# A change to a kernel

A Trainium2 kernel in Tile. Each change is traced through the code before it is run; then its result is given, and at the end why.

## The inputs

From the reference program:

~~~python
D_MODEL = 1024
BATCH = 1
SEQ = 1024
DEPTH = 2
GRID_W = 64
CTX_LEN = 256
EPS = 1e-6
N_MOD = 6
RET_HEADS = 4
RET_DK = 128
RET_DV = 128
RET_CHUNK = 128
ROPE_BASE = 10000.0
FNET_GROUPS = 4
FNET_CH = 128
DN_HEADS = 4
DN_DK = 128
DN_DV = 128
DN_CHUNK = 64
DN_CONV = 3
SGU_GROUPS = 4
SGU_CH = 128
SGU_CHUNK = 128
MOE_GROUPS = 4
MOE_EXP_PER_GROUP = 8
MOE_EXPERTS = MOE_GROUPS * MOE_EXP_PER_GROUP
MOE_TOP_K = 2
MOE_HIDDEN = 512
MOE_BLOCK = 128
RET_QK = RET_HEADS * RET_DK
RET_V = RET_HEADS * RET_DV
FNET_W = FNET_GROUPS * FNET_CH
E_K = RET_QK
E_V = 2 * RET_QK
E_G = 2 * RET_QK + RET_V
E_F = 2 * RET_QK + 2 * RET_V
EVEN_IN = E_F + FNET_W
EVEN_MIX = RET_V + FNET_W
DN_QK = DN_HEADS * DN_DK
DN_V = DN_HEADS * DN_DV
SGU_W = SGU_GROUPS * SGU_CH
O_K = DN_QK
O_V = 2 * DN_QK
O_Z = 2 * DN_QK + DN_V
O_A = O_Z + DN_V
O_U = O_A + 4 * DN_HEADS
O_S = O_U + SGU_W
ODD_IN = O_S + SGU_W
ODD_MIX = DN_V + SGU_W
kernel_name = 'hybrid_prefix_diffusion_block'
F32 = jnp.float32
~~~

The reference program's inputs, by name, type and shape:

~~~text
x: float32 [1, 1024, 1024]
c: float32 [1, 1024]
ctx: float32 [1, 256, 1024]
c_ctx: float32 [1024]
norm1_w: float32 [2, 1024]
norm2_w: float32 [2, 1024]
ada_w: float32 [2, 1024, 6144]
ada_b: float32 [2, 6144]
even_w_in: float32 [1, 1024, 2560]
ret_decay_logit: float32 [1, 2, 4]
ret_gn_w: float32 [1, 512]
even_w_out: float32 [1, 1024, 1024]
odd_w_in: float32 [1, 1024, 3088]
dn_conv_w: float32 [1, 3, 1536]
dn_a_log: float32 [1, 2, 4]
dn_dt_bias: float32 [1, 2, 4]
dn_norm_w: float32 [1, 128]
sgu_w: float32 [1, 4, 128, 128]
sgu_b: float32 [1, 4, 128]
odd_w_out: float32 [1, 1024, 1024]
router_g_w: float32 [2, 1024, 4]
router_g_b: float32 [2, 4]
router_e_w: float32 [2, 1024, 32]
router_e_b: float32 [2, 32]
moe_w_gate: float32 [2, 32, 1024, 512]
moe_w_up: float32 [2, 32, 1024, 512]
moe_w_down: float32 [2, 32, 512, 1024]
final_norm_w: float32 [1024]
~~~

## The kernel

This version passes the check below. Parts that the changes do not touch are left out, as marked.

~~~python
import math
from contextlib import ExitStack
import numpy as np
import concourse.bass as bass
import concourse.tile as tile
from concourse import mybir
F32 = mybir.dt.float32
F32R = mybir.dt.float32r
BF16 = mybir.dt.bfloat16
F16 = mybir.dt.float16
I32 = mybir.dt.int32
AF = mybir.ActivationFunctionType
OP = mybir.AluOpType
AX = mybir.AxisListType
PSUM = bass.MemoryType.PSUM
DRAM = bass.MemoryType.DRAM
P = 128
D = 1024
KD = D // P
NCTX = 256
NLAT = 1024
# ... lines 22 to 28 stand in the diff
    t = np.arange(NLAT)
    inv = np.power(np.float32(10000.0), -(np.arange(32, dtype=np.float32)) / np.float32(32)).astype(np.float32)
    row = (t // 64).astype(np.float32)
    col = (t % 64).astype(np.float32)
    ang = np.concatenate([row[:, None] * inv, col[:, None] * inv], -1).astype(np.float32).astype(np.float64)
    cs, sn = np.cos(ang).T.astype(np.float32), np.sin(ang).T.astype(np.float32)
# ... lines 35 to 68 left out
    tv = [list(range(10)), [n - 2 for n in ORDER1] + [0, 0]]
# ... lines 70 to 72 left out
class Lane:
    def __init__(self, gens, n):
        self.wait, self.live, self.n = list(gens), [], n
    def run(self, times):
        for _ in range(times):
            while self.wait and len(self.live) < self.n:
                self.live.append(self.wait.pop(0))
            if not self.live:
                return
            self.live = [g for g in self.live if (g() if callable(g) else next(g, 0) is None)]
class Emit:
# ... lines 84 to 86 left out
    def copy_act(self, out, in_, scale=1.0):
        self.nc.scalar.activation(out, in_, AF.Copy, scale=scale)
    def rsqrt(self, pool, x, n, name, scale=1.0, eps=EPS):
# ... lines 90 to 95 left out
        v.tensor_scalar(out=xe, in0=x, scalar1=scale, scalar2=eps, op0=OP.mult, op1=OP.add)
# ... lines 97 to 106 left out
    def split(self, pool, raw, shape, name, after=None):
        hi = pool.tile(shape, F32R, name=name + "h", tag=name + "h")
        lo = pool.tile(shape, F32R, name=name + "l", tag=name + "l")
        a = self.nc.scalar.activation(hi, raw, AF.Copy)
        b = self.nc.vector.tensor_tensor(out=lo, in0=raw, in1=hi.bitcast(F32), op=OP.subtract)
# ... lines 112 to 117 left out
        m(ps, lhsT=lh, rhs=rh, start=start, stop=False)
        m(ps, lhsT=lh, rhs=rl, start=False, stop=False)
        m(ps, lhsT=ll, rhs=rh, start=False, stop=stop)
    def run(self, upto=99):
        tc, nc = self.tc, self.nc
        with ExitStack() as st:
            self.cst = st.enter_context(tc.tile_pool(name="cst", bufs=1))
            self.dr = st.enter_context(tc.tile_pool(name="dr", bufs=1, space=DRAM))
            self.rt = st.enter_context(tc.tile_pool(name="rt", bufs=1))
            self.consts()
            self.ada_setup()
            self.xs = [self.t["ctx"][0, 0:128], self.t["ctx"][0, 128:256]] + [self.t["x"][0, i * 128:(i + 1) * 128] for i in range(8)]
            self.rawn = 2112
            self.tags = {"op": ("op", 2), "lg": ("lg", 1)}
            with tc.tile_pool(name="raw", bufs=4, reuse_waits="tile") as self.raw:
                self.layer0_a()
                if upto <= 1:
                    return
                self.layer0_b()
                if upto <= 2:
                    self.nc.sync.dma_start(self.dbg["x1"], self.x1_d)
                    self.nc.sync.dma_start(self.dbg["h2"], self.h2_d)
                    self.nc.sync.dma_start(self.dbg["lgt"], self.lgt)
                    return
                self.layer1_pre()
                self.moe(0, 0, self.layer1_ws)
            self.raw = self.wring
            self.layer1()
            self.moe(1, 2)
            self.wst.close()
    def consts(self):
        nc, t = self.nc, self.t
        self.ident = self.cst.tile([P, P], F32, name="ident")
        nc.sync.dma_start(self.ident, t["k_ident"])
        self.id16 = self.cst.tile([P, P], F16, name="id16")
        nc.vector.tensor_copy(self.id16, self.ident)
        self.one = self.cst.tile([P, 1], F32, name="one1")
        nc.vector.memset(self.one, 1.0)
        self.rq = self.cst.tile([P, 8, 4], F32, name="rq")
        self.idm = self.cst.tile([P, P], F16, name="idm")
        nc.vector.tensor_scalar(out=self.idm, in0=self.ident, scalar1=-4096.0, scalar2=None, op0=OP.mult)
    def ada_setup(self):
        nc, t, c = self.nc, self.t, self.cst
# ... lines 161 to 176 left out
    def ada_steps(self, layer, blk, pool, ps):
        nc, t = self.nc, self.t
        box = {}
        def step(k):
            w = self.raw.tile([P, self.rawn], F32, name="raw", tag="raw")[:, 0:2048]
            nc.sync.dma_start(w, t["ada_w"][layer, k * P:(k + 1) * P, blk * 2048:(blk + 1) * 2048])
            if k == 0:
                acc = box["a"] = ps.tile([P, 512], F32, name="adaps", tag="ada", bufs=1)
                b = pool.tile([4, 512], F32, name="adab", tag="adab", bufs=1)
                nc.sync.dma_start(b, t["ada_b"][layer, blk * 2048:(blk + 1) * 2048].rearrange("(j c) -> j c", j=4))
# ... lines 187 to 202 left out
            S, A, nw = [(self.Sc, self.Ac, self.n1c), (self.S2c, None, None), (None, self.A2c, self.n2c)][blk]
            for i in range(2):
                if S is not None:
                    nc.vector.tensor_copy(col(S[:, layer, i]), tv[:, :, 2 * blk:2 * blk + 2, i])
                if A is not None:
                    j = 2 if blk == 0 else 0
                    nc.vector.scalar_tensor_tensor(out=col(A[:, layer, i]), in0=tv[:, :, j:j + 2, i], scalar=1.0, in1=col(nw[:, layer]), op0=OP.add, op1=OP.mult)
            if blk > 0:
                for j in range(4):
                    c0 = blk * 2048 + j * 512
                    nc.gpsimd.dma_start(self.mods[layer][:, c0:c0 + 512], row[32 * j:32 * j + 2, :])
        return [lambda k=k: step(k) for k in range(KD)]
    def bcast(self, pool, src, name, bufs=None):
# ... lines 216 to 218 left out
    def mod_row(self, layer, which, i):
        return self.mods[layer][which:which + 1, i * D:(i + 1) * D]
    def mod_scale(self, pool, layer, w, which, i, name):
        a = self.bcast(pool, self.mod_row(layer, which, i), name)
# ... lines 223 to 227 left out
    def transpose_in(self, ps, x, xt):
        nc = self.nc
        for half in range(2):
# ... lines 231 to 233 left out
            nc.scalar.activation(xt[:, half * 4:half * 4 + 4, :], tp, AF.Copy)
    def norm_T(self, wk, ps, x):
# ... lines 236 to 239 left out
        r = self.rsqrt(wk, ss, 1, "nr", scale=1.0 / D)
# ... lines 241 to 244 left out
    def modulate(self, layer, i, hT, xt):
# ... lines 246 to 248 left out
        hi, lo = [h[:, :, o:o + P] for h in hT[b]]
        for k in range(KD):
            nc.vector.tensor_scalar(out=xt[:, k], in0=xt[:, k], scalar1=self.Ac[:, layer, w, k:k + 1],
                                    scalar2=self.Sc[:, layer, w, k:k + 1], op0=OP.mult, op1=OP.add)
        nc.scalar.activation(hi, xt, AF.Copy)
# ... lines 254 to 257 left out
    def wpiece(self, pool, W, c0, n=2):
        nc = self.nc
        raw = self.raw.tile([P, self.rawn], F32, name="raw", tag="raw")[:, 0:KD * n * P].rearrange("p (k c) -> p k c", k=KD)
        nc.sync.dma_start(raw, W[:, c0:c0 + n * P].rearrange("(k p) c -> p k c", p=P))
        for m in range(n):
            yield self.split(pool, raw[:, :, m * P:(m + 1) * P], [P, KD, P], "w")
    def layer0_a(self):
# ... lines 265 to 271 left out
        W = t["even_w_in"][0]
        pool = lambda s, **k: s.enter_context(tc.tile_pool(reuse_waits="tile", **k))
        with ExitStack() as st:
            self.hst = ExitStack()
            h01 = pool(self.hst, name="hT", bufs=1)
            self.ada_begin(pool(st, name="ada", bufs=1))
            h2 = pool(st, name="hT2", bufs=1)
            hT = [tuple((h2 if b == 2 else h01).tile([P, KD, n], F32R, name=f"hT{x}{b}") for x in "hl") for b, (t0, n) in enumerate(BLKS)]
            f = lambda a: a.rearrange("p k n -> p (k n)").rearrange("p (i k n) -> p i k n", k=4, n=512)
            h0, h1 = [[f(x) for x in hT[b]] for b in range(2)]
            self.wo_at = {1: [x[:, 0] for x in h0], 0: [x[:, 0] for x in h1], 3: [x[:, 1] for x in h1]}
            wsp = pool(st, name="w", bufs=3)
            sg = pool(st, name="sg", bufs=2)
            ps = pool(st, name="ips", bufs=1, space=PSUM)
            bg = []
            with ExitStack() as s2:
# ... lines 288 to 295 left out
                def wv_half(h):
                    raw = self.raw.tile([P, self.rawn], F32, name="raw", tag="raw")[:, 0:2048].rearrange("p (k c) -> p k c", k=KD)
                    nc.sync.dma_start(raw, W[:, 1024 + h * 256:1280 + h * 256].rearrange("(k p) c -> p k c", p=P))
                    c = slice(h * 256, h * 256 + 256)
                    nc.scalar.activation(wvh[:, :, c], raw, AF.Copy)
                    nc.vector.tensor_tensor(out=wvl[:, :, c], in0=raw, in1=wvh[:, :, c].bitcast(F32), op=OP.subtract)
                xt = {}
                for i, f in enumerate(self.ada_steps(0, 0, sg, ps)):
# ... lines 304 to 308 left out
                self.modulate(0, 0, hT, xt.pop(0))
                wv_half(1)
                xt[2] = self.norm_T(wk, ps, xload(2))
                self.modulate(0, 1, hT, xt.pop(1))
                for blk in ((0, 1), (0, 2), (1, 0), (1, 1), (1, 2)):
                    bg += self.ada_steps(*blk, sg, ps)
                for i in range(10):
                    if i + 3 < 10:
                        xt[i + 3] = self.norm_T(wk, ps, xload(i + 3))
                    if i + 2 < 10:
                        self.modulate(0, i + 2, hT, xt.pop(i + 2))
                    b, o = self.place(i)
                    acc = ps.tile([P, 512], F32, name="acc", tag="acc", bufs=4)
                    for c in (slice(0, 256), slice(256, 512)) if i == 0 else (slice(0, 512),):
                        for k in range(KD):
                            self.mm3(acc[:, c], hT[b][0][:, k, o:o + P], hT[b][1][:, k, o:o + P], wvh[:, k, c], wvl[:, k, c], k == 0, k == KD - 1)
# ... lines 325 to 330 left out
    def inproj0(self, st, hT, W, wsp, sg, ps, bg, pool):
# ... lines 332 to 349 left out
        self.wo, self.wsc = {}, [self.gw[:, h:h + 1] for h in range(4)] + [None] * 4
        units = [(s, b) for s in range(14) for b in range(3)] + [(s, b) for b in range(3) for s in (14, 15)]
        w = {}
        for u, (s, b) in enumerate(units):
            what, ch = seq[s]
            t0, n = BLKS[b]
            if b == 0:
# ... lines 357 to 361 left out
                if what == "q" and ch == 0:
                    ret = self.ret_begin(ps)
                if ch % 2 == 0:
                    pieces = self.wpiece(wsp, W, cols[what] + ch * P)
                w[s] = next(pieces)
                if what == "f":
                    ft[ch] = fp.tile([P, NTOK], F32, name="ft", tag="ft")
            wh, wl = w[s]
            acc = ps.tile([P, 512], F32, name="acc", tag="acc", bufs=4)
            for k in range(KD):
                self.mm3(acc[:, 0:n], wh[:, k, :], wl[:, k, :], hT[b][0][:, k, :], hT[b][1][:, k, :], k == 0, k == KD - 1)
            if what == "f":
                nc.scalar.activation(ft[ch][:, t0:t0 + n], acc[:, 0:n], AF.Copy)
            else:
                self.evac0(what, ch, b, t0, n, acc, sg, rope)
            if bg and (b or s % 2):
                bg.pop(0)()
            if ret:
                ret.pop(0)()
            if s == 15 and b < 2:
                self.wo.update(self.load_wout(None, t["even_w_out"][0], self.wsc, [(1,), (0, 3)][b], self.wo_at))
            if b == 2:
                for f in ch_todo.pop(s, []):
# ... lines 385 to 387 left out
    def evac0(self, what, ch, b, t0, n, acc, sg, rope):
        nc = self.nc
        e = sg.tile([P, 512], F32, name="e", tag="e")
        dst = {"q": self.qT_d, "k": self.kT_d, "g": self.gT_d}[what]
        if what in "qk" and b > 0:
            l0 = t0 - NCTX
            a = sg.tile([P, 512], F32, name="ra", tag="ra", bufs=1)
# ... lines 395 to 398 left out
        else:
            nc.scalar.activation(e[:, 0:n], acc[:, 0:n], AF.Silu if what == "g" else AF.Copy)
        nc.gpsimd.dma_start(dst[ch * P:(ch + 1) * P, t0:t0 + n], e[:, 0:n])
    def fnet(self, g, ft, fp, ps, chcs, tok, tokc):
# ... lines 403 to 408 left out
        for c2 in range(5):
# ... lines 410 to 412 left out
            nc.scalar.activation(ac if c2 == 0 else X[:, 2 * c2 - 2:2 * c2, :], p, AF.Copy)
# ... lines 414 to 416 left out
        A, S = OP.add, OP.subtract
# ... lines 418 to 420 left out
        tt(out=Y[:, 4:8], in0=X[:, 0:4], in1=X[:, 4:8], op=S)
        Z = fp.tile([P, 8, 256], F32, name="fx", tag="fx")
        tt(out=Z[:, 0:2], in0=Y[:, 0:2], in1=Y[:, 2:4], op=A)
        tt(out=Z[:, 2:4], in0=Y[:, 0:2], in1=Y[:, 2:4], op=S)
        tt(out=Z[:, 4, re], in0=Y[:, 4, re], in1=Y[:, 6, im], op=A)
        tt(out=Z[:, 4, im], in0=Y[:, 4, im], in1=Y[:, 6, re], op=S)
        tt(out=Z[:, 6, re], in0=Y[:, 4, re], in1=Y[:, 6, im], op=S)
        tt(out=Z[:, 6, im], in0=Y[:, 4, im], in1=Y[:, 6, re], op=A)
        M = ac
        tt(out=M[:, 0], in0=Y[:, 5], in1=Y[:, 7], op=S)
        tt(out=M[:, 1], in0=Y[:, 5], in1=Y[:, 7], op=A)
        tt(out=Z[:, 5, re], in0=M[:, 0, re], in1=M[:, 1, im], op=A)
        tt(out=Z[:, 5, im], in0=M[:, 0, im], in1=M[:, 1, re], op=S)
        tt(out=Z[:, 7, re], in0=M[:, 1, re], in1=M[:, 0, im], op=A)
        tt(out=Z[:, 7, im], in0=M[:, 1, im], in1=M[:, 0, re], op=S)
        G = fp.tile([P, 8, 256], F32, name="fx", tag="fx")
        tt(out=G[:, 0], in0=Z[:, 0], in1=Z[:, 1], op=A)
        tt(out=G[:, 4], in0=Z[:, 0], in1=Z[:, 1], op=S)
        tt(out=G[:, 2, re], in0=Z[:, 2, re], in1=Z[:, 3, im], op=A)
        tt(out=G[:, 2, im], in0=Z[:, 2, im], in1=Z[:, 3, re], op=S)
        tt(out=G[:, 6, re], in0=Z[:, 2, re], in1=Z[:, 3, im], op=S)
# ... lines 442 to 449 left out
        def tokens():
            yT = fp.tile([P, 8, 256], F32, name="fx", tag="fx").rearrange("p a b -> p (a b)")[:, 0:NTOK]
            for q in range(3):
# ... lines 453 to 462 left out
                nc.scalar.activation(o, p[:, 0:n, :], AF.Copy)
            nc.gpsimd.dma_start(self.yT_d[g * P:(g + 1) * P, :], yT)
        return tokens
    def decay_tables(self, pool, tmp):
# ... lines 467 to 470 left out
        nc.scalar.activation(lg, lg, AF.Exp, scale=-1.0)
# ... lines 472 to 482 left out
        nc.scalar.activation(self.gch, lg, AF.Exp, scale=128.0)
        E = tmp.tile([P, 2, 4, P], F32, name="dtab2")
        for d in range(2):
            v.tensor_scalar(out=self.wfb[:, 4 * d:4 * d + 4], in0=lg[:, 4 * d:4 * d + 4], scalar1=pos[:, d:d + 1], scalar2=None, op0=OP.mult)
            for h in range(4):
                nc.scalar.activation(self.rowd[:, d, h], row1[:, d * P:(d + 1) * P], AF.Exp, scale=lg[:, 4 * d + h:4 * d + h + 1])
                nc.scalar.activation(E[:, d, h], dist, AF.Exp, scale=lg[:, 4 * d + h:4 * d + h + 1])
# ... lines 490 to 494 left out
    def ret_begin(self, ps):
        tc, nc = self.tc, self.nc
        self.b0 = ExitStack()
        b0 = self.b0.enter_context(tc.tile_pool(name="b0", bufs=1, side="right", reuse_waits="tile"))
        self.SB_d = self.dr.tile([10, P, 512], F32, name="SB_d")
        with tc.tile_pool(name="dtp", bufs=1, side="right", reuse_waits="tile") as tmp:
            self.decay_tables(b0, tmp)
        wk = self.wk0 = self.b0.enter_context(tc.tile_pool(name="wk0", bufs=2, side="right", reuse_waits="tile"))
# ... lines 503 to 535 left out
    def layer0_b(self):
        tc, nc, t = self.tc, self.nc, self.t
        pool = lambda s, **k: s.enter_context(tc.tile_pool(reuse_waits="tile", **k))
        with ExitStack() as st:
            b1 = pool(st, name="b1", bufs=1)
# ... lines 541 to 544 left out
            for s in range(12):
                if s < 10:
                    m[s] = self.ret_chunk(wk, ps, s)
                if s == 0:
                    wo = {**self.wo, **self.load_wout(b1, t["even_w_out"][0], self.wsc, (2,))}
                    self.mid_setup(0, b1)
                if 0 < s < 11:
                    o[s - 1] = self.outproj(0, wk, ps, s - 1, *m.pop(s - 1), wo)
                if s > 1:
                    self.router(0, wk, ps, s - 2, *o.pop(s - 2))
                    if s - 2 in (2, 5, 7, 9):
                        self.route_part(ps, *{2: (0, 3, "kv"), 5: (3, 3, "kv"), 7: (6, 2, "kv"), 9: (8, 2, "sc")}[s - 2])
        self.b0.close()
        self.hst.close()
    def load_wout(self, pool, W, scales, qs=(1, 0, 3, 2), at={}):
        nc = self.nc
        wo = {}
        for q in qs:
            nh, kh = divmod(q, 2)
            raw = self.raw.tile([P, self.rawn], F32, name="raw", tag="raw")[:, 0:2048].rearrange("p (k c) -> p k c", k=4)
            nc.sync.dma_start(raw, W[kh * 512:(kh + 1) * 512, nh * 512:(nh + 1) * 512].rearrange("(k p) c -> p k c", p=P))
            hi, lo = at.get(q) or [pool.tile([P, 4, 512], F32R, name=f"wo{x}{q}") for x in "hl"]
            if scales[kh * 4] is None:
                nc.scalar.activation(hi, raw, AF.Copy)
                nc.vector.tensor_tensor(out=lo, in0=raw, in1=hi.bitcast(F32), op=OP.subtract)
            else:
                for k in range(4):
                    s = scales[kh * 4 + k]
                    nc.scalar.activation(hi[:, k], raw[:, k], AF.Copy, scale=s)
                    nc.vector.scalar_tensor_tensor(out=lo[:, k], in0=raw[:, k], scalar=s, in1=hi[:, k].bitcast(F32), op0=OP.mult, op1=OP.subtract)
            wo[nh, kh] = (hi, lo)
        return wo
    def mid_setup(self, layer, b1):
        nc, t = self.nc, self.t
        self.modp = b1
        self.x1_d = self.dr.tile([NTOK, D], F32, name=f"x1_d{layer}")
        self.h2_t0 = 2 * layer
        self.h2_d = self.dr.tile([NTOK - 2 * layer * P, D], F32, name=f"h2_d{layer}")
        self.wr = b1.tile([P, KD, 36], F32, name="wr")
        nc.sync.dma_start(self.wr[:, :, 0:4], t["router_g_w"][layer].rearrange("(k p) c -> p k c", p=P))
        nc.sync.dma_start(self.wr[:, :, 4:36], t["router_e_w"][layer].rearrange("(k p) c -> p k c", p=P))
        self.rb = b1.tile([P, 36], F32, name="rb")
        nc.sync.dma_start(self.rb[:, 0:4], t["router_g_b"][layer:layer + 1, :].to_broadcast([P, 4]))
        nc.sync.dma_start(self.rb[:, 4:36], t["router_e_b"][layer:layer + 1, :].to_broadcast([P, 32]))
        self.route_begin(layer, 2 * layer)
        self.modset = self.rset = None
    def ret_chunk(self, wk, ps, n):
# ... lines 592 to 600 left out
        for d, S in ((0, SF), (1, SB)):
            if S is not None:
# ... lines 603 to 606 left out
        sm = wk.tile([P, 4, P], F32, name="sm", tag="sm", bufs=2)
        v.tensor_tensor(out=sm, in0=sc, in1=self.DS, op=OP.mult)
        o = ps.tile([P, 4, P], F32, name="o", tag="o")
        for h in range(4):
            l = [(qd[:, d, h, :], S[:, h, :]) for d, S in ((0, SF), (1, SB)) if S is not None] + [(sm[:, h, :], vv[:, h, :])]
# ... lines 612 to 623 left out
        y = wk.tile([P, 4, P], F32, name="y", tag="sm", bufs=2)
# ... lines 625 to 631 left out
    def mix_split(self, wk, a, b):
# ... lines 633 to 635 left out
        for j, src in ((4, b), (0, a)):
            nc.scalar.activation(mh[:, j:j + 4], src, AF.Copy)
            nc.vector.tensor_tensor(out=ml[:, j:j + 4], in0=src, in1=mh[:, j:j + 4].bitcast(F32), op=OP.subtract)
        return mh, ml
    def outproj(self, layer, wk, ps, n, mh, ml, wo):
        nc = self.nc
        v = nc.vector
        which = 1 if (layer == 0 and n < 2) else 0
        if self.modset != which:
            self.modset = which
            b1 = self.modp
            self.g1 = self.bcast(b1, self.mod_row(layer, which, 2), "g1")
            self.S2 = self.bcast(b1, self.mod_row(layer, which, 3), "S2")
            n2w = self.bcast(wk, self.t["norm2_w"][layer:layer + 1, :], "h2", bufs=1)
            self.A2 = self.mod_scale(b1, layer, n2w, which, 4, "A2")
        x = wk.tile([P, D], F32, name="x", tag="x", bufs=3)
        nc.sync.dma_start(x, self.xs[n])
        ss = wk.tile([P, 1], F32, name="ss", tag="ss")
        for nh in range(2):
            op = ps.tile([P, 512], F32, name="op", tag=self.tags["op"][0], bufs=self.tags["op"][1])
            for i, k in enumerate((4, 5, 6, 7, 0, 1, 2, 3)):
# ... lines 657 to 663 stand in the diff
        h2 = wk.tile([P, D], F32, name="h2", tag="h2", bufs=1)
        nc.scalar.activation(h2, x, AF.Square, accum_out=ss)
        r = self.rsqrt(wk, ss, 1, "n2", scale=1.0 / D)
        v.scalar_tensor_tensor(out=h2, in0=x, scalar=r, in1=self.A2, op0=OP.mult, op1=OP.mult)
        nc.gpsimd.tensor_tensor(out=h2, in0=h2, in1=self.S2, op=OP.add)
        r0 = (n - self.h2_t0) * P
        nc.gpsimd.dma_start(self.h2_d[r0:r0 + P, :], h2)
        return x, r, which
    def router(self, layer, wk, ps, i, x, r, which):
        nc = self.nc
        v = nc.vector
        if self.rset != which:
            self.rset = which
            self.wra, self.rk = self.wr, self.rb
            if layer == 0:
                self.wra, self.rk = self.modp.tile([P, KD, 36], F32, name="wra"), self.modp.tile([P, 36], F32, name="rk")
            lg = ps.tile([P, 36], F32, name="lgk", tag=self.tags["lg"][0], bufs=self.tags["lg"][1])
            for k in range(KD):
                nc.tensor.matmul(lg, lhsT=self.S2c[:, layer, which, k:k + 1].to_broadcast([P, P]), rhs=self.wr[:, k, :], start=(k == 0), stop=(k == KD - 1))
            v.tensor_tensor(out=self.rk, in0=lg, in1=self.rb, op=OP.add)
            v.tensor_tensor(out=self.wra, in0=self.wr, in1=self.A2c[:, layer, which, :, None].to_broadcast([P, KD, 36]), op=OP.mult)
        xT = wk.tile([P, KD, P], F32, name="h2T", tag="h2T", bufs=1)
        for half in range(2):
# ... lines 687 to 689 left out
            nc.scalar.activation(xT[:, half * 4:half * 4 + 4], tp, AF.Copy)
# ... lines 691 to 694 left out
    def chunk_T(self, pool, src, n, tag, bufs=None):
# ... lines 696 to 698 left out
    def flat(self, pool, src, tag, bufs=None):
# ... lines 700 to 702 left out
    def route_begin(self, layer, t0):
# ... lines 704 to 711 left out
        tv = t["k_tokv"][:, 10 * layer:10 * layer + NT]
# ... lines 713 to 716 left out
    def route_part(self, ps, a, n, tag):
# ... lines 718 to 723 left out
        scr = self.raw.tile([P, self.rawn], F32, name="raw", tag="raw")
        at = [0]
        def sm(*sh):
# ... lines 727 to 729 left out
            assert at[0] <= self.rawn
# ... lines 731 to 737 left out
        iota, tri, ones = sm(P), sm(P), sm(P)
# ... lines 739 to 742 left out
        def first_max(x, k, ds):
            m, e, r, o = sm(n), sm(n, k), sm(n), sm(n, k)
# ... lines 745 to 751 left out
        big, li = sm(n, 4, 8), sm(n, 8)
# ... lines 753 to 755 left out
        l2 = sm(n, 8)
# ... lines 757 to 759 left out
        for o in (o1, o2):
            f = sm(n, 4, 8)
            tt(out=f, in0=bc(og[:, :, :, None], n, 4, 8), in1=bc(o[:, :, None, :], n, 4, 8), op=OP.mult)
            oh.append(f.rearrange("p n g e -> p n (g e)"))
        M, C = sm(n, 32), sm(n + 1, 32)
# ... lines 765 to 780 left out
        ov = sm(2, n, 32)
        for k in range(2):
            tt(out=ov[:, k], in0=oh[k], in1=bc(self.tokg[:, tl, k, 0:1], n, 32), op=OP.mult)
        Bs = [sm(P) for _ in range(2 if n == 1 else 3)]
# ... lines 785 to 802 left out
        d, sg, e2, w1 = sm(n, 4), sm(n), sm(n), sm(n)
# ... lines 804 to 807 left out
        red(out=sg, in_=d, op=OP.add, axis=AX.X)
        v.reciprocal(sg, sg)
        ts(out=w1, in0=e2, scalar1=1.0, scalar2=None, op0=OP.add)
        v.reciprocal(w1, w1)
        tt(out=self.tokg[:, tl, 0, 1], in0=w1, in1=sg, op=OP.mult)
# ... lines 813 to 820 left out
    def route_end(self, wk, xp, ps):
# ... lines 822 to 827 left out
        def sm(*sh, dt=F32):
            n[0] += 1
            return xp.tile([P, *sh], dt, name=f"v{n[0]}")
        self.ovi, self.ovl, self.osi, self.ogi = sm(32, dt=I32), sm(2, 20), sm(20, dt=I32), sm(20, dt=I32)
        self.iota = sm(P)
        nc.sync.dma_start(self.iota, self.t["k_iota"])
        nb, ni = sm(32), sm(32, dt=I32)
# ... lines 835 to 839 left out
        cu = [sm(32), sm(32)]
# ... lines 841 to 849 left out
        ej, bj, ob = sm(20), sm(20), sm(20)
# ... lines 851 to 860 left out
        yield
        kb, ki, kr = sm(2 * NT), sm(2 * NT, dt=I32), sm(2 * NT)
# ... lines 863 to 870 left out
        ind = sm(g, 2, 20)
        for q in range(4):
            yield
# ... lines 874 to 891 left out
    def moe(self, layer, t0, tail=None):
# ... lines 893 to 896 left out
        WG, WU, WD = t["moe_w_gate"][layer], t["moe_w_up"][layer], t["moe_w_down"][layer]
        h2 = self.h2_d
        self.y2_d = self.dr.tile([2 * NR, D], F32, name=f"y2_d{layer}")
        with ExitStack() as st:
# ... lines 901 to 913 left out
            nw = [0]
            def load(src):
                nw[0] += 1
                if nw[0] <= NW:
                    w = mw.tile([P, 2048], F32, name="mx", tag="mx", bufs=NW)
                elif nw[0] % 3:
                    w = self.raw.tile([P, self.rawn], F32, name="raw", tag="raw")[:, 0:2048]
# ... lines 921 to 935 left out
            def parts(w):
                for k in range(0, 4, 2):
                    hi, lo = self.split(ms, w[:, k:k + 2], [P, 2, 512], "mw", head.pop() if head else None)
                    for j in range(2):
                        yield k + j, hi[:, j], lo[:, j]
            def rows_T(x):
                xh = wk.tile([P, KD, P], F32R, name="xTh", tag="xTh")
                xl = wk.tile([P, KD, P], F32R, name="xTl", tag="xTl")
                for h in range(2):
# ... lines 945 to 947 left out
                    nc.scalar.activation(xh[:, h * 4:h * 4 + 4], tp, AF.Copy)
# ... lines 949 to 970 left out
            def down(aT, w, gate):
                y = wk.tile([P, D], F32, name="ye", tag="ye", bufs=NY)
                for h in range(2):
# ... lines 974 to 976 left out
                    self.moe_act = nc.scalar.activation(y[:, h * 512:(h + 1) * 512], acc, AF.Copy, scale=gate)
# ... lines 978 to 980 left out
            def ahead(n):
                while todo and len(have) < n:
                    have.append(load(todo.pop(0)))
            def first(e):
                ahead(10)
                w = [have.pop(0) for _ in range(6)]
# ... lines 987 to 1009 left out
    def moe_rest(self, wk, xp, xe, load, halves, gather, scatter, rows_T, gate_up, act, act_T, down):
# ... lines 1011 to 1022 left out
        with ExitStack() as st:
# ... lines 1024 to 1038 left out
    def layer1_pre(self):
        self.wst = ExitStack()
        self.wring = self.wst.enter_context(self.tc.tile_pool(name="wring", bufs=4, side="right", reuse_waits="tile"))
    def layer1_ws(self):
        nc = self.nc
        W = self.t["odd_w_in"][0]
        self.ws = []
        for cols in ([(2576, 264)], [(2840, 248), (2048, 16)]):
            raw = self.raw.tile([P, 2112], F32, name="raw", tag="raw")
            r3 = raw.rearrange("p (k c) -> p k c", k=KD)
# ... lines 1049 to 1052 left out
            hi, lo = [self.wring.tile([P, 2112], F32R, name="wr" + x, tag="raw") for x in "hl"]
            self.after(nc.scalar.activation(hi, raw, AF.Copy), self.moe_act)
            nc.vector.tensor_tensor(out=lo, in0=raw, in1=hi.bitcast(F32), op=OP.subtract)
            self.ws.append([w.rearrange("p (k c) -> p k c", k=KD) for w in (hi, lo)])
    def layer1(self):
# ... lines 1058 to 1068 left out
        self.v_d = dr.tile([NTOK, 512], F32, name="v1_d")
        self.kx_d = dr.tile([10, P, 1024], F32, name="kx_d")
        self.row_d = dr.tile([80, P], F32, name="row_d")
        self.E_d = dr.tile([20, P, 512], F32, name="E_d")
        self.U_d = dr.tile([20, P, 512], F32, name="U_d")
        pool = lambda s, **k: s.enter_context(tc.tile_pool(reuse_waits="tile", **k))
# ... lines 1075 to 1081 stand in the diff
            wo_at = {q: [f(x, q % 2) for x in hT[1 if q < 2 else 2]] for q in range(4)}
            ps = pool(s1, name="ips1", bufs=1, space=PSUM)
            with ExitStack() as st:
                raw = pool(st, name="raw1", bufs=2)
                cp = pool(st, name="cp1", bufs=1)
                sg = pool(st, name="sg1", bufs=2)
                self.abt = cp.tile([P, 10, 16], F32, name="abt")
                with ExitStack() as s2:
                    wk = pool(s2, name="nx1", bufs=2)
                    for i in range(10):
                        xn = self.combine(wk, i)
                        xt = xn.rearrange("p (k c) -> p k c", k=KD)
# ... lines 1094 to 1126 stand in the diff
        x = wk.tile([P, D], F32, name="x", tag="x", bufs=3)
        y = wk.tile([P, 2, D], F32, name="y2", tag="y2")
        r0 = i * P
        nc.sync.dma_start(y, self.y2_d[2 * r0:2 * r0 + 2 * P, :].rearrange("(p k) d -> p k d", k=2))
        if i in (0, 2):
            self.G2 = self.bcast(wk, self.mod_row(0, 1 if i < 2 else 0, 5), "G2")
# ... lines 1133 to 1141 left out
        r = self.rsqrt(wk, ss, 1, "nr", scale=1.0 / D)
        nc.scalar.activation(xn, x, AF.Copy, scale=r)
        return xn
    def inproj_s(self, sg, ps, i, hT):
# ... lines 1146 to 1148 left out
        if i == 1:
            acc = ps.tile([P, 512], F32, name="acc", tag="acc", bufs=3)
            w = self.ws[1]
            for k in range(KD):
                self.mm3(acc[0:16, 0:256], w[0][:, k, 248:264], w[1][:, k, 248:264], hT[0][0][:, k, :], hT[0][1][:, k, :], k == 0, k == KD - 1)
            ac = sg.tile([16, 256], F32, name="ac", tag="e")
            nc.scalar.activation(ac, acc[0:16, 0:256], AF.Copy)
# ... lines 1156 to 1161 left out
        s = sg.tile([P, 512], F32, name="s", tag="e")
        for half, w in enumerate(self.ws):
            acc = ps.tile([P, 512], F32, name="acc", tag="acc", bufs=3)
            for k in range(KD):
                self.mm3(acc[:, 0:264], hT[b][0][:, k, o:o + P], hT[b][1][:, k, o:o + P], w[0][:, k, :], w[1][:, k, :], k == 0, k == KD - 1)
# ... lines 1167 to 1171 left out
    def sgu(self, sg, ps, i, wsT, sb):
        nc = self.nc
        v = nc.vector
        s = self.flat(sg, self.s_d[i * P:(i + 1) * P, :], "e")
        s6 = sg.tile([P, 4, 6], F32, name="s6", tag="s6")
        mv = sg.tile([P, 4, 2], F32, name="mv", tag="mv")
        for g in range(4):
            v.bn_stats(out=s6[:, g, :], in_=s[:, g, :])
            v.bn_aggr(out=mv[:, g, :], in_=s6[:, g, :])
        r = self.rsqrt(sg, mv[:, :, 1], 4, "sr")
        for g in range(4):
            v.tensor_scalar(out=s[:, g, :], in0=s[:, g, :], scalar1=mv[:, g, 0:1], scalar2=r[:, g:g + 1], op0=OP.subtract, op1=OP.mult)
        tp = ps.tile([P, 4, P], F32, name="tp", tag="tp", bufs=2)
        for g in range(4):
# ... lines 1186 to 1192 stand in the diff
        cw = cp.tile([P, 12, 3], F32, name="cw")
        for j in range(3):
# ... lines 1195 to 1201 stand in the diff
        nc.sync.dma_start(lf, t["k_lvl"])
        v.tensor_copy(self.lv0, lf[:, 0:256].rearrange("p (d c) -> p d c", d=2))
        v.tensor_copy(self.lvc, lf[:, 256:1024].rearrange("p (l d c) -> p l d c", l=6, d=2))
        wsT = cp.tile([P, 4, P], F32, name="wsT")
        wsr = sg.tile([P, 4, P], F32, name="e", tag="e")
        nc.sync.dma_start(wsr, t["sgu_w"][0].rearrange("g p q -> p g q"))
# ... lines 1208 to 1210 left out
        nc.scalar.activation(wsT, tp, AF.Copy)
        sb = cp.tile([P, 4, P], F32, name="sb")
        nc.sync.dma_start(sb, t["sgu_b"].rearrange("a g p -> a (g p)").to_broadcast([P, 512]).rearrange("q (g p) -> q g p", g=4))
        self.dn_gates(cp, gp, ps)
        order = (0, 1, 9, 2, 8, 3, 7, 4, 6, 5)
        decay = Lane([lambda n=n: self.dn_decay(dp, n) for n in order], 1)
        def pieces():
            for c0 in (512, 1024, 0, 1536, 2064):
                for ch in range(4):
                    r = raw.tile([P, KD, P], F32, name="raw1", tag="raw1")
                    nc.sync.dma_start(r, W[:, c0 + ch * P:c0 + ch * P + P].rearrange("(k p) c -> p k c", p=P))
                    w = self.wring.tile([P, 2112], F32R, name="wr", tag="raw")[:, 0:2048].rearrange("p (s k c) -> p s k c", s=2, k=KD)
                    nc.scalar.activation(w[:, 0], r, AF.Copy)
                    v.tensor_tensor(out=w[:, 1], in0=r, in1=w[:, 0].bitcast(F32), op=OP.subtract)
                    yield w
        it = pieces()
        w = {}
        names = [(what, ch) for what in "kvqzu" for ch in range(4)]
        units = [(s, b) for s in range(18) for b in range(3) if b or s < 8] + [(s, b) for b in (1, 2) for s in (18, 19)]
        prep = None
        for s, b in units:
            if s not in w:
                w[s] = next(it)
            what, ch = names[s]
            conv = {"k": 4, "v": 8, "q": 0}.get(what)
            if (what, ch, b) == ("v", 0, 0):
                gst.close()
                pp = pool(pst, name="pp1", bufs=1)
# ... lines 1239 to 1251 stand in the diff
                self.mm3(acc[:, 0:n], w[s][:, 0, k, :], w[s][:, 1, k, :], hT[b][0][:, k, :], hT[b][1][:, k, :], k == 0, k == KD - 1)
            if conv is None:
                e = sg.tile([P, 512], F32, name="e", tag="e")
                nc.scalar.activation(e, acc, AF.Silu if what == "z" else AF.Gelu)
                nc.gpsimd.dma_start((self.zT_d if what == "z" else self.uT_d)[ch * P:(ch + 1) * P, t0:t0 + n], e)
            else:
                self.conv1(sg, ps, what, ch, b, n, conv, cw, acc)
            if what == "k":
                decay.run(1)
            elif what in "vq":
# ... lines 1262 to 1272 stand in the diff
        L = NCTX if b == 0 else NLAT
        if b < 2:
            self.xr = sg.tile([P, NLAT + 2], F32, name="xr", tag="xr")
            v.memset(self.xr[:, 0:1], 0.0)
            v.memset(self.xr[:, L + 1:L + 2], 0.0)
        xr = self.xr
        o = 1 + (512 if b == 2 else 0)
        nc.scalar.activation(xr[:, o:o + n], acc[:, 0:n], AF.Copy)
        if b == 1:
# ... lines 1282 to 1288 stand in the diff
        g0 = 0 if b == 0 else NCTX
        if what == "v":
            for j in range(0, L // P, 4):
                m = min(4, L // P - j)
                tp = ps.tile([P, 4, P], F32, name="tp", tag="tp", bufs=2)
                for q in range(m):
                    nc.tensor.transpose(tp[:, q, :], y[:, (j + q) * P:(j + q + 1) * P], self.ident)
                e = sg.tile([P, 4, P], F32, name="e", tag="e")
                nc.scalar.activation(e[:, 0:m], tp[:, 0:m], AF.Copy)
                t0 = g0 + j * P
                nc.gpsimd.dma_start(self.v_d[t0:t0 + m * P, ch * P:(ch + 1) * P].rearrange("(m p) c -> p m c", p=P), e[:, 0:m])
        else:
            nc.gpsimd.dma_start((self.kT_d if what == "k" else self.qT_d)[ch * P:(ch + 1) * P, g0:g0 + L], y)
        if what == "q":
            nc.scalar.activation(xr[:, 0:L], y, AF.Square)
            p = ps.tile([P, 8], F32, name="qn", tag="tp", bufs=2)
            for m in range(8):
                nc.tensor.matmul(p[:, m:m + 1], lhsT=xr[:, m * P:(m + 1) * P], rhs=self.one, start=True, stop=True)
            v.tensor_copy(self.rq[:, :, ch], p)
            if ch == 3:
                rq = self.rq.rearrange("p m h -> p (m h)")
                v.tensor_copy(rq, self.rsqrt(sg, rq, 32, "qr"))
    def dn_gates(self, cp, gp, ps):
# ... lines 1312 to 1327 left out
        self.beta, self.G, self.eg, self.et, self.el, self.neg = [T(n, rt) for n in ("dbeta", "dG", "deg", "det", "del", "dneg")]
# ... lines 1329 to 1333 left out
        nc.scalar.activation(u, u, AF.Exp, scale=-1.0)
        nc.scalar.activation(self.beta, self.abt[:, :, 8:16], AF.Exp, scale=-1.0)
# ... lines 1336 to 1339 left out
        v.tensor_scalar(out=self.beta, in0=self.beta, scalar1=1.0, scalar2=None, op0=OP.add)
        v.reciprocal(self.beta, self.beta)
# ... lines 1342 to 1374 left out
    def dn_prep(self, pp, ps, n):
        nc = self.nc
        v = nc.vector
        b4 = lambda a: a[:, :, None].to_broadcast([P, 4, P])
# ... lines 1379 to 1388 left out
        v.tensor_tensor(out=kx[:, 1], in0=tp, in1=b4(r), op=OP.mult)
        yield
# ... lines 1391 to 1393 left out
        nc.scalar.activation(kx[:, 0], tp, AF.Copy)
        nc.gpsimd.dma_start(self.kx_d[n], kx.rearrange("p s h c -> p (s h c)"))
        kk = ps.tile([P, 4, P], F32, name="kk", tag="tp", bufs=2)
        for h in range(4):
            nc.tensor.matmul(kk[:, h, :], lhsT=kx[:, 0, h, :], rhs=kx[:, 0, h, :], start=True, stop=True)
        yield
# ... lines 1400 to 1408 stand in the diff
            v.tensor_tensor(out=U[d], in0=A[d], in1=m4(self.lv0[:, 1 - d, :]), op=OP.mult)
        yield
        for d in range(2):
            tq = ps.tile([P, 4, P], F16, name="tq", tag=("c1", "o")[d])
            for h in range(4):
                nc.tensor.transpose(tq[:, h, :], U[d][:, h, :], self.id16)
            nc.scalar.activation(T[d], tq, AF.Copy)
        for l in range(1, 7):
            yield
# ... lines 1418 to 1424 left out
            for d in range(2):
# ... lines 1426 to 1432 left out
                nc.scalar.activation(self.half(T[d], l, d), blk(tu[:, 0]), AF.Copy)
                nc.scalar.activation(Uc, blk(tu[:, 1]), AF.Copy)
        yield
        Rh, Rl, Wd = {}, {}, {}
        for d in range(2):
# ... lines 1438 to 1443 left out
            nc.scalar.activation(Rh[d], p, AF.Copy, scale=-1.0)
            v.scalar_tensor_tensor(out=Rl[d], in0=p, scalar=-1.0, in1=Rh[d], op0=OP.mult, op1=OP.subtract)
        yield
        for d in range(2):
# ... lines 1448 to 1450 left out
            nc.scalar.activation(Wd[d], p, AF.Copy, scale=1.0 / 4096)
        yield
# ... lines 1453 to 1461 left out
    def dn_chunk(self, wk, ps, n, d, S, j):
# ... lines 1463 to 1466 left out
        b4 = lambda a: a[:, :, None].to_broadcast([P, 4, P])
# ... lines 1468 to 1476 left out
        if j > 0:
            p = ps.tile([P, 4, P], F32, name="ks", tag=f"c{d}")
            for h in range(4):
                nc.tensor.matmul(p[:, h, :], lhsT=kx[:, 0, h, :], rhs=S[:, h, :], start=True, stop=True)
            for h in range(4):
                stt(out=vv[:, h, :], in0=p[:, h, :], scalar=col(self.neg, h), in1=vv[:, h, :], op0=OP.mult, op1=OP.add)
        if j < 9:
            nc.gpsimd.tensor_tensor(out=kx[:, 1], in0=kx[:, 1], in1=b4(self.et[:, n, ds_]), op=OP.mult)
        yield
# ... lines 1486 to 1489 left out
        v.tensor_tensor(out=vn, in0=p, in1=b4(self.beta[:, n, ds_]), op=OP.mult)
        if lat:
# ... lines 1492 to 1496 left out
            for h in range(4):
                nc.tensor.matmul(qs[:, h, :], lhsT=qT[:, h, :], rhs=S[:, h, :], start=True, stop=True)
        yield
        if j < 9:
# ... lines 1501 to 1503 left out
            if j == 0:
                v.tensor_copy(S, p)
            else:
                for h in range(4):
                    stt(out=S[:, h, :], in0=S[:, h, :], scalar=col(self.el, h), in1=p[:, h, :], op0=OP.mult, op1=OP.add)
        if lat:
# ... lines 1510 to 1513 left out
            if first:
                self.OF[n] = self.ofp.tile([P, 4, P], F32, name=f"OF{n}")
                nc.scalar.activation(self.OF[n], o, AF.Copy)
# ... lines 1517 to 1521 left out
    def dn_out(self, wk, ps, n):
        nc = self.nc
        v = nc.vector
        m = n - 2
        b4 = lambda a: a[:, :, None].to_broadcast([P, 4, P])
        o = self.OF[n]
        zT = self.chunk_T(wk, self.zT_d, n, "zT")
        uT = self.chunk_T(wk, self.uT_d, n, "uT")
        gs = self.chunk_T(wk, self.gsT_d, n, "gs")
        nc.gpsimd.tensor_tensor(out=uT, in0=uT, in1=gs, op=OP.mult)
        ss, rho = [wk.tile([P, 4], F32, name=x, tag=x) for x in ("oss", "rho")]
        sq = wk.tile([P, 4, P], F32, name="sq", tag="sm", bufs=2)
        nc.scalar.activation(sq, o, AF.Square)
        v.tensor_reduce(out=ss, in_=sq, op=OP.add, axis=AX.X)
        sc = float(np.float32(128.0) ** np.float32(-0.5))
        v.tensor_scalar(out=rho, in0=self.rq[:, m, :], scalar1=sc, scalar2=None, op0=OP.mult)
        v.tensor_tensor(out=ss, in0=ss, in1=rho, op=OP.mult)
        v.tensor_tensor(out=ss, in0=ss, in1=rho, op=OP.mult)
        r = self.rsqrt(wk, ss, 4, "qr", scale=1.0 / 128)
        v.tensor_tensor(out=rho, in0=rho, in1=r, op=OP.mult)
        v.tensor_tensor(out=o, in0=o, in1=b4(rho), op=OP.mult)
        tp = ps.tile([P, 4, P], F32, name="tp", tag="tp", bufs=2)
        for h in range(4):
            nc.tensor.transpose(tp[:, h, :], o[:, h, :], self.ident)
        v.tensor_tensor(out=zT, in0=tp, in1=zT, op=OP.mult)
        return self.mix_split(wk, zT, uT)
# ... lines 1548 to 1560 left out
    def final(self, wk):
        nc = self.nc
        v = nc.vector
        for i, x in enumerate(self.fx):
            y = self.raw.tile([P, self.rawn], F32, name="raw", tag="raw")[:, 0:2048].rearrange("p (a d) -> p a d", a=2)
# ... lines 1566 to 1571 left out
            r = self.rsqrt(wk, ss, 1, "nr", scale=1.0 / D)
            v.scalar_tensor_tensor(out=x, in0=x, scalar=r, in1=self.fw, op0=OP.mult, op1=OP.mult)
            nc.scalar.dma_start(self.out[0, i * P:(i + 1) * P, :], x)
_INS = ["x", "c", "ctx", "c_ctx", "norm1_w", "norm2_w", "ada_w", "ada_b", "even_w_in", "ret_decay_logit", "ret_gn_w",
        "even_w_out", "odd_w_in", "dn_conv_w", "dn_a_log", "dn_dt_bias", "dn_norm_w", "sgu_w", "sgu_b", "odd_w_out",
        "router_g_w", "router_g_b", "router_e_w", "router_e_b", "moe_w_gate", "moe_w_up", "moe_w_down", "final_norm_w"]
def kernel(**inputs):
# ... lines 1579 to 1591 left out
    with tile.TileContext(nc) as tc:
        Emit(tc, t, out).run()
    r = _run(nc, [arrays], core_ids=[0])
    return r.results[0]["out_0"]
~~~

## The check

Each version is built for the chip and then run in the instruction-level simulator with its race detector on. The run must end, and the outputs must be finite and agree with the reference within bounds. A version can fail by a data race, a semaphore race, a deadlock, NaN or inf, wrong values, a read of memory that it has not written, or a refusal by the build. The simulator fills memory that was never written with NaN and refuses most reads of bytes that still belong to an earlier tile. Tile gives a tile its slot at its first write; tiles of one tag take their slots in the order in which the code first writes them, while other ready work may be reordered; a deadlock over slots is found when the kernel is built. The race detector takes semaphore waits and drains, with what follows from them, as order. Queue order serves between TensorE's matmuls and transposes, except in the row-tile case below; on another engine it does not order a compute instruction's write after an earlier compute instruction's read, whatever the distance. It also counts as data races, when nothing orders them, two engines on one PSUM bank and 32-partition quadrant, reads included; two matmuls from different row tiles of one tiling mode into one bank and quadrant; and two Pool instructions in which different Q7 cores both read or both write the same 16 partitions, the cores being counted from each operand's start partition. A wait on an engine's compute instruction covers its earlier compute instructions. Most reads of SBUF or PSUM bytes last written under another tensor's name are refused, padding included.

## Change 1, to the kernel above

~~~diff
--- before.py
+++ after.py
@@ -22,7 +22,7 @@
 NTOK = NCTX + NLAT
 EPS = 1e-6
 BLKS = [(0, 256), (256, 512), (768, 512)]
-ORDER1 = [6, 5, 7, 4, 8, 3, 9, 2]
+ORDER1 = [5, 6, 4, 7, 3, 8, 2, 9]
 PREP, CHAIN = 3, 2
 def host_consts():
     c = {}
@@ -657,7 +657,7 @@
                 wh, wl = wo[nh, k // 4]
                 self.mm3(op, mh[:, k, :], ml[:, k, :], wh[:, k % 4, :], wl[:, k % 4, :], i == 0, i == KD - 1)
             c = slice(nh * 512, nh * 512 + 512)
-            y = wk.tile([P, 512], F32, name="yg", tag="sm", bufs=2)
+            y = (wk if layer == 0 else self.co).tile([P, 512], F32, name="yg", tag="sm", bufs=2)
             v.tensor_tensor(out=y, in0=op, in1=self.g1[:, c], op=OP.mult)
             nc.gpsimd.tensor_tensor(out=x[:, c], in0=y, in1=x[:, c], op=OP.add)
         nc.gpsimd.dma_start(self.x1_d[n * P:(n + 1) * P, :], x)
@@ -1075,7 +1075,7 @@
         self.tags = {"op": ("acc", 3), "lg": ("acc", 3)}
         with ExitStack() as s1:
             h12 = pool(s1, name="hU", bufs=1)
-            h0st, ofst = ExitStack(), ExitStack()
+            h0st, ckst = ExitStack(), ExitStack()
             h0 = pool(h0st, name="hU0", bufs=1, side="right")
             hT = [tuple((h12 if b else h0).tile([P, KD, n], F32R, name=f"hU{x}{b}") for x in "hl") for b, (t0, n) in enumerate(BLKS)]
             f = lambda a, i: a.rearrange("p k n -> p (k n)").rearrange("p (i k n) -> p i k n", k=4, n=512)[:, i]
@@ -1094,33 +1094,37 @@
                         self.transpose_in(ps, xn, xt)
                         self.modulate(1, i, hT, xt)
                         self.inproj_s(sg, ps, i, hT)
-                self.inproj1(hT, raw, cp, sg, ps, pool, h0st, ofst)
+                self.inproj1(hT, raw, cp, sg, ps, pool, h0st, ckst, wo_at)
             b1 = pool(s1, name="c1", bufs=1)
             wk = pool(s1, name="cw", bufs=1)
-            nw = b1.tile([P, 1], F32, name="dnw")
-            nc.sync.dma_start(nw, t["dn_norm_w"].rearrange("a p -> p a"))
             self.mid_setup(1, b1)
-            wo = self.load_wout(b1, t["odd_w_out"][0], [nw] * 4 + [None] * 4, (1, 0, 3, 2), wo_at)
-            mm, hh = {}, {}
+            self.wo.update(self.load_wout(None, t["odd_w_out"][0], self.wsc, (3, 2), wo_at))
+            mm, hh = self.mm, {}
             for i in range(10):
-                if i < 8:
-                    mm[i] = self.dn_out(wk, ps, ORDER1[i])
+                if 0 < i < 8:
+                    while self.steps < 7 + i // 2:
+                        self.chain.run(1)
+                    mm[i] = self.dn_out(self.co, ps, ORDER1[i])
                 if 0 < i < 9:
-                    hh[i - 1] = self.outproj(1, wk, ps, ORDER1[i - 1], *mm.pop(i - 1), wo)
+                    hh[i - 1] = self.outproj(1, wk, ps, ORDER1[i - 1], *mm.pop(i - 1), self.wo)
                 if i > 1:
                     self.router(1, wk, ps, i - 2, *hh.pop(i - 2))
                     if i - 2 in (2, 5, 7):
                         self.route_part(ps, *{2: (0, 3, "c0"), 5: (3, 3, "c0"), 7: (6, 2, "c1")}[i - 2])
-            ofst.close()
+            ckst.close()
     def delta_chain(self, ck, ps):
-        S = [self.ofp.tile([P, 4, P], F32, name=f"S{d}") for d in range(2)]
+        S = [ck.tile([P, 4, P], F32, name=f"S{d}", bufs=1) for d in range(2)]
         self.OF = {}
         o0, o1 = list(range(10)), [1, 0] + list(range(9, 1, -1))
         for j in range(10):
+            self.steps = j
             gens = [self.dn_chunk(ck, ps, o[j], d, S[d], j) for d, o in enumerate((o0, o1))]
             while gens:
                 gens = [g for g in gens if next(g, 0) is None]
-                yield
+                if gens:
+                    yield
+            self.steps = j + 1
+            yield
     def combine(self, wk, i):
         nc = self.nc
         v = nc.vector
@@ -1186,7 +1190,7 @@
             nc.tensor.matmul(tp[:, g, :], lhsT=s[:, g, :], rhs=wsT[:, g, :], start=True, stop=True)
         v.tensor_tensor(out=s, in0=tp, in1=sb, op=OP.add)
         nc.gpsimd.dma_start(self.gsT_d.rearrange("(g p) t -> p g t", p=P)[:, :, i * P:(i + 1) * P], s)
-    def inproj1(self, hT, raw, cp, sg, ps, pool, h0st, ofst):
+    def inproj1(self, hT, raw, cp, sg, ps, pool, h0st, ckst, wo_at):
         tc, nc, t = self.tc, self.nc, self.t
         v = nc.vector
         W = t["odd_w_in"][0]
@@ -1195,7 +1199,10 @@
             nc.sync.dma_start(cw[:, :, j], t["dn_conv_w"][0, j:j + 1, :].rearrange("a (b p) -> p (a b)", p=P))
         self.lv0 = cp.tile([P, 2, P], BF16, name="lv0")
         self.lvc = cp.tile([P, 6, 2, 64], BF16, name="lvc")
-        pst, gst, ckst = ExitStack(), ExitStack(), ExitStack()
+        pst, gst = ExitStack(), ExitStack()
+        nw = self.cst.tile([P, 1], F32, name="dnw")
+        nc.sync.dma_start(nw, t["dn_norm_w"].rearrange("a p -> p a"))
+        self.wo, self.wsc = {}, [nw] * 4 + [None] * 4
         gp = pool(gst, name="gp", bufs=1)
         dp = pool(gst, name="dp", bufs=3)
         lf = dp.tile([P, 1024], F32, name="lvf", tag="dec")
@@ -1239,13 +1246,15 @@
                 self.dn_prep_begin(pp)
                 prep = Lane([self.dn_prep(pp, ps, n) for n in order], 2)
                 sgu = Lane([lambda n=n: self.sgu(sg, ps, n, wsT, sb) for n in range(2, 10)], 1)
-            if (what, ch) == ("z", 0) and b == 1:
+            if (what, ch, b) == ("q", 0, 1):
+                h0st.close()
+                ck = pool(ckst, name="ck", bufs=2, side="right")
+                self.chain = Lane([self.delta_chain(ck, ps)], 1)
+            if (what, ch, b) == ("z", 0, 1):
                 prep.run(999)
                 pst.close()
-                h0st.close()
-                self.ofp = pool(ofst, name="of", bufs=1, side="right")
-                ck = pool(ckst, name="ck", bufs=4, side="right")
-                chain = Lane([self.delta_chain(ck, ps)], 1)
+                self.ofp = pool(ckst, name="of", bufs=1, side="right")
+                self.co = pool(ckst, name="co", bufs=1, side="right")
             t0, n = BLKS[b]
             acc = ps.tile([P, 512], F32, name="acc", tag="acc", bufs=3)
             for k in range(KD):
@@ -1262,11 +1271,16 @@
                 prep.run(PREP)
                 if b == 1:
                     sgu.run(1)
+                if what == "q" and ch > 0 and b:
+                    self.chain.run(1)
+                    assert self.steps < 2 or b == 2
             else:
-                chain.run(CHAIN)
-        for lane in (sgu, chain):
-            lane.run(999)
-        ckst.close()
+                self.chain.run(CHAIN)
+            if s == 19:
+                self.wo.update(self.load_wout(None, t["odd_w_out"][0], self.wsc, [(1,), (0,)][b - 1], wo_at))
+            if s == 18 and b == 2:
+                sgu.run(999)
+                self.mm = {0: self.dn_out(self.co, ps, ORDER1[0])}
     def conv1(self, sg, ps, what, ch, b, n, conv, cw, acc):
         nc = self.nc
         v = nc.vector
@@ -1282,7 +1296,7 @@
             return
         y = sg.tile([P, NLAT], F32, name="cy", tag="cy", bufs=1)[:, 0:L]
         c = conv + ch
-        v.tensor_scalar(out=y, in0=xr[:, 1:L + 1], scalar1=cw[:, c, 1:2], scalar2=None, op0=OP.mult)
+        nc.scalar.activation(y, xr[:, 1:L + 1], AF.Copy, scale=cw[:, c, 1:2])
         v.scalar_tensor_tensor(out=y, in0=xr[:, 0:L], scalar=cw[:, c, 0:1], in1=y, op0=OP.mult, op1=OP.add)
         v.scalar_tensor_tensor(out=y, in0=xr[:, 2:L + 2], scalar=cw[:, c, 2:3], in1=y, op0=OP.mult, op1=OP.add)
         nc.scalar.activation(y, y, AF.Silu)
@@ -1400,9 +1414,9 @@
         A, Al, T, U = {}, {}, {}, {}
         for d in range(2):
             AT = self.flat(pp, self.E_d[2 * n + d], "E1", bufs=3)
+            nc.gpsimd.tensor_tensor(out=AT, in0=AT, in1=b4(self.beta[:, n, 4 * d:4 * d + 4]), op=OP.mult)
             A[d], Al[d], T[d], U[d] = [pp.tile([P, 4, P], F16, name=f"{x}16{d}", tag=f"{x}16{d}", bufs=2) for x in ("A", "L", "T", "U")]
-            for h in range(4):
-                v.scalar_tensor_tensor(out=AT[:, h, :], in0=kk[:, h, :], scalar=self.beta[:, n, 4 * d + h:4 * d + h + 1], in1=AT[:, h, :], op0=OP.mult, op1=OP.mult)
+            v.tensor_tensor(out=AT, in0=kk, in1=AT, op=OP.mult)
             nc.gpsimd.affine_select(out=AT, in_=AT, pattern=[[0, 4], [1, P]], base=0, channel_multiplier=-1, compare_op=OP.not_equal, fill=1.0)
             nc.scalar.activation(A[d], AT, AF.Copy, scale=4096.0)
             v.scalar_tensor_tensor(out=Al[d], in0=AT, scalar=4096.0, in1=A[d], op0=OP.mult, op1=OP.subtract)
~~~

### Trace

1. The diff in order.
- ORDER1 is reordered.
- `yg` moves to `self.co` (tag "sm") in layer 1.
- `ofst` becomes `ckst`, which now outlives `inproj1`.
- `wo` is loaded in three places, and `nw` moves to `cst`.
- The tail loop runs the chain on demand, and `dn_out` of position 0 is emitted earlier.
- `delta_chain` puts S in `ck` and counts `self.steps`.
- `ck` opens at (q,0,1) with bufs=2; `of` and `co` open at (z,0,1).
- `conv1`'s first tap moves to ScalarE.
- `dn_prep` multiplies AT by beta on GpSimd, then by `kk` in one VectorE op.

2. ORDER1: does token routing follow it? The host table is `[n - 2 for n in ORDER1] + [0, 0]`, built from the same name. `outproj` stores by chunk with `r0 = (n - self.h2_t0) * P`, while `router` goes by position. The new list is a permutation of 2..9. Lines 70 to 72 and 1548 to 1560 are left out; the printed uses agree.

3. Unit order. `names` gives k 0-3, v 4-7, q 8-11, z 12-15, u 16-19. Units with b=0 exist only for s<8. Are the two new triggers reachable? Yes: (q,0,1) is (8,1) and (z,0,1) is (12,1).

4. `h0st.close()` at (8,1): is hT[0] still read? The b=0 units end at s=7, and `inproj_s` ran before `inproj1`. No printed later read uses hT[0]. On the right side, `wring` lies below; h0 is popped before `ck`, `of` and `co` are pushed, and `ckst` pops those three in reverse before `self.wst.close()`. The stack order is sound.

5. Chain steps. `dn_chunk` shows two yields, so three segments; others may hide in left-out lines. With three, the old loop yielded three times per step. The new one yields twice inside plus once after `self.steps = j + 1`, also three. The q calls come at ch 1,2,3 and b 1,2: six runs. Run 3 sets steps=1, run 5 (ch 3, b 1) leaves steps at 1, and run 6 sets steps=2 with b==2. `assert self.steps < 2 or b == 2` holds, and more segments only lower the count.

6. Do steps 0 and 1 need anything not yet emitted? They take chunks (0,1) and (1,0), which are context, so `self.ofp` is not reached by `if lat:`. Their `kx_d`, `U_d` data come from `dn_prep`. Prep starts at (v,0,0), two lanes in order 0,1, three runs per unit. The printed yields of `dn_prep` come to about twelve, so the first pair ends around thirteen runs, about the fifth v unit. By (9,1) there have been over forty runs. `v_d` was stored by `conv1` of v. Step 2 first runs at (12,1), after `prep.run(999)` and after `ofp` exists; a generator suspended at the trailing yield has not begun j=2.

7. PSUM tags. Chain and prep now coexist on "c0" and "c1", each with one slot. In prep, `tq` is written by transposes and read by the `T[d]` copy before any yield; `tu` is consumed in its own round. In the chain, `ks` is consumed in its segment. `qs` crosses a yield, but only for latent chunks, when prep is over. No printed holder waits on a later writer of its own tag. Lines 1486 to 1503 are partly hidden.

8. The early `dn_out` at s==18, b==2, for chunk 5. Does the last u channel exist by then? Tail units run (18,1),(19,1),(18,2),(19,2). Chunk 5 is tokens 640..767, inside BLKS[1] = 256..767, so every z and u channel with b=1 is stored before. `gsT_d` is already complete at `sgu.run(999)`. `rq` is finished at q ch 3.

9. Is OF[5] complete there? Forward reaches chunk n at j=n, backward at j=11-n, so chunk 5 needs j=5 and 6: steps 7. Runs by then are 6 + 15 units × 2 = 36. Three segments finish the chain; four give 9 steps; five give 7. Only six or more segments would fall short, which would need three or more hidden yields.

10. The tail's waits, `7 + i // 2`: i=1 chunk 6 needs 7, has 7. i=2 chunk 4 needs 8, has 8; i=3 chunk 7 needs 8. i=4 and 5, chunks 3 and 8, need 9. i=6 and 7, chunks 2 and 9, need 10, have 10. Exact throughout. The loop ends because the generator sets steps to 10 on its last trailing yield. `mm[0]` is popped at i=1 and position 7 at i=8.

11. `route_part` with "c0" at i=4 while the chain may still have step 9 left: its tiles enter the tag queue between chain tiles. The chain's earlier tiles do not depend on routing, so the slot frees without a cycle.

12. `co` with one buffer: does `mix_split` of position i block `outproj` of i-1? It need not wait for the release of the previous mh/ml, since these have `bufs=2`; `outproj(i-1)` is emitted after it. And `outproj(i-1)` needs, among others, "acc", "x" and "sm" slots; `sq` of i is written first in "sm" and freed by `tensor_reduce`, independent of mh. Hence `yg` gets its slot. Moving `yg` along with `sq` keeps the shapes equal, [P,512] against [P,4,128].

13. The `wo` loads. q=1 writes hT[1] half 1 at (19,1), after that unit's matmuls, which are the last readers of hT[1]; q=0 writes hT[1] half 0 at (19,2). q=3 and 2 write hT[2] after `inproj1`. Slots in `wring`: w16..w19 fill the four, raw for q=1 takes w16's, already done; raw for q=0 takes w17's. w18 and w19 stay until b=2. `scales[4]` is None for q=1, and for q=0 `nw` is the scale, loaded at the start of `inproj1`. All four (nh, kh) keys are present before i=1.

14. Lifetimes past `inproj1`: `cp`, `sg` and `raw` close; would the chain need them if it went on? The chain reads beta, el, et, neg, which `T(n, rt)` places outside `cp`, and DRAM tensors. `lv0` and `lvc` serve prep only. S lies in `ck`, with names S0 and S1 as before.

15. `conv1`: ScalarE `Copy` with a [P,1] scale is `scale * in`, as the Trainium skill's ScalarE page states. y is fully written before the two VectorE taps. Tile adds the cross-engine waits.

16. `dn_prep`: the GpSimd op has AT and beta in SBUF, so the PSUM prohibition is respected. The VectorE op has one PSUM input, `kk`, as the Trainium skill's PSUM page allows. beta[:, n, 4d:4d+4] broadcasts over the last axis just as the old per-head scalar did. The product regroups to the same value up to rounding.

17. Space: while pp1 lives, `ck` takes the place of h0's 16 KiB; its tile list lies in left-out lines, so no total can be formed. The reduction from bufs 4 to 2 offsets part of it.

18. Weighing: no printed line yields a fault. The riskiest new access is the early read of OF[5], zT and uT for chunk 5; the unit order and the run count of 36 close it. Remaining doubts are hidden SBUF totals and hidden yields. The forecast is a pass.

Verdict before the run: it passes the check (chance of passing: 77 in 100).

### Result

The version passed the check.

## Why change 1 passed

A near version produced NaN or inf:

~~~text
NonfiniteError: uT1_d_12438 has 16384 nan elements, 25%
~~~

From that version to this one:

~~~diff
--- before.py
+++ after.py
@@ -23,5 +23,5 @@
 EPS = 1e-6
 BLKS = [(0, 256), (256, 512), (768, 512)]
-ORDER1 = [6, 5, 7, 4, 8, 3, 9, 2]
+ORDER1 = [5, 6, 4, 7, 3, 8, 2, 9]
 PREP, CHAIN = 3, 2
 def host_consts():
~~~

The riskiest access is the early `self.mm = {0: self.dn_out(self.co, ps, ORDER1[0])}`, emitted under `if s == 18 and b == 2`. `dn_out` reads `self.chunk_T(wk, self.uT_d, n, "uT")`, which covers four channels. The tail of `units` is (18,1), (19,1), (18,2), (19,2), so u channel 3 has its b=1 columns stored but not its b=2 columns.

`ORDER1 = [5, 6, 4, 7, 3, 8, 2, 9]` keeps this right. Chunk 5 is tokens 640 to 767, inside the block `(256, 512)`, so all four channels are written.

The near version differs only in that line and starts with 6. Chunk 6 is tokens 768 to 895, in the block `(768, 512)`. Its channel-3 part is stored only by unit (19,2), emitted after the read. A 4 × 128 × 128 read holds 65536 elements; one channel is 16384, exactly the 25% NaN reported for `uT1_d`.

The rule comes from the code: Tile can order a read only after writes already emitted. The NaN fill of unwritten memory is the checker's. In the kernel before the change, the old order was safe because `dn_out` ran after `inproj1` had emitted every unit.

On a chip. No chip run of this version is shown, and a pass in the simulator leaves that open.

The trace in hindsight. Step 8 decided it: it asked whether the last u channel exists, listed the four tail units and placed chunk 5 in 256..767. Recounting agrees: 6 + 15 × 2 = 36 chain runs; forward j=5 and backward j=6 give 7 steps; the tail needs 7, 8, 8, 9, 9, 10, 10. 

Step 2 (host table and later uses), step 7 (`qs`, `tu`), step 9 (number of segments), step 11 and step 12 (tiles of `mix_split`) rested partly on left-out lines. The pass settles for the checker the open doubts on SBUF space, hidden yields and PSUM slot cycles. The near version's run bears out step 8's question, though the trace did not test 6 as the first chunk.

To carry over. When a consumer is moved ahead of the last units of a producer loop, check for the exact chunk it reads that every channel's store is emitted before it; the order in which chunks are consumed can decide this.
